# A change to a kernel

A Trainium2 kernel in raw Bass. Each change is traced through the code before it is run; then its result is given, and at the end why.

## The inputs

From the reference program:

~~~python
D_MODEL = 2048
BATCH = 1
SEQ = 256
DEPTH = 1
EPS = 1e-6
NSA_HEAD_DIM = 128
NSA_HEADS = D_MODEL // 256
NSA_KV_GROUPS = 2
NSA_HPG = NSA_HEADS // NSA_KV_GROUPS
NSA_WIDTH = NSA_HEADS * NSA_HEAD_DIM
NSA_KV_WIDTH = NSA_KV_GROUPS * NSA_HEAD_DIM
CMP_BLOCK = 32
CMP_STRIDE = 16
SLC_BLOCK = 64
SLC_TOPK = 16
WINDOW = 512
Q_BLOCK = 128
SEL_BIG = 1e6
RWKV_HEAD_DIM = 64
RWKV_HEADS = D_MODEL // 128
RWKV_WIDTH = RWKV_HEADS * RWKV_HEAD_DIM
W_RANK = 64
A_RANK = 64
G_RANK = 160
LNX_EPS = 64e-5
NSA_COLS = NSA_WIDTH + 6 * NSA_KV_WIDTH + 3 * NSA_HEADS
RWKV_COLS = 3 * RWKV_WIDTH + W_RANK + A_RANK + G_RANK
IN_COLS = NSA_COLS + RWKV_COLS
MIX_WIDTH = NSA_WIDTH + RWKV_WIDTH
MEM_TOKENS = 256
MEM_HEADS = 4
MEM_HEAD_DIM = D_MODEL // MEM_HEADS
N_GROUPS = 4
EXPERTS_PER_GROUP = 8
N_EXPERTS = N_GROUPS * EXPERTS_PER_GROUP
TOP_K_INNER = 2
EXPERT_FF = 256
kernel_name = "hymba_nsa_rwkv7_hiermoe_layer"
~~~

The reference program's inputs, by name, type and shape:

~~~text
x: float32 [1, 256, 2048]
mem: float32 [1, 256, 2048]
ln1_g: float32 [1, 2048]
w_in: float32 [1, 2048, 5944]
cmp_pos_k: float32 [1, 32, 128]
cmp_w1_k: float32 [1, 4096, 128]
cmp_w2_k: float32 [1, 128, 128]
cmp_pos_v: float32 [1, 32, 128]
cmp_w1_v: float32 [1, 4096, 128]
cmp_w2_v: float32 [1, 128, 128]
nsa_norm_g: float32 [1, 1024]
rwkv_mu: float32 [1, 3360]
rwkv_w0: float32 [1, 1024]
rwkv_w_up: float32 [1, 64, 1024]
rwkv_a0: float32 [1, 1024]
rwkv_a_up: float32 [1, 64, 1024]
rwkv_g_up: float32 [1, 160, 1024]
rwkv_k_k: float32 [1, 1024]
rwkv_k_a: float32 [1, 1024]
rwkv_r_k: float32 [1, 16, 64]
rwkv_lnx_g: float32 [1, 1024]
rwkv_lnx_b: float32 [1, 1024]
w_out: float32 [1, 2048, 2048]
ln_mem_g: float32 [1, 2048]
ln2_g: float32 [1, 2048]
wq_mem: float32 [1, 2048, 2048]
wk_mem: float32 [1, 2048, 2048]
wv_mem: float32 [1, 2048, 2048]
wo_mem: float32 [1, 2048, 2048]
ln3_g: float32 [1, 2048]
router_group_w: float32 [1, 2048, 4]
router_group_b: float32 [1, 4]
router_expert_w: float32 [1, 2048, 32]
router_expert_b: float32 [1, 32]
moe_w_gate: float32 [1, 32, 2048, 256]
moe_w_up: float32 [1, 32, 2048, 256]
moe_w_down: float32 [1, 32, 256, 2048]
lnf_g: float32 [2048]
~~~

## The kernel

This version passes the check below. Parts that the changes do not touch are left out, as marked.

~~~python
from contextlib import ExitStack
import concourse.bass as bass
from concourse import mybir
F32 = mybir.dt.float32
F32R = mybir.dt.float32r
I32 = mybir.dt.int32
ALU = mybir.AluOpType
ACT = mybir.ActivationFunctionType
AX = mybir.AxisListType
P = 128
T, D = 256, 2048
NT = T // P
NC = D // P
EPS = 1e-6
HD = 128
NH, NG = 8, 2
# ... lines 17 to 20 left out
CH = 64
# ... lines 22 to 27 left out
NGR, EPG, NE, FF = 4, 8, 32, 256
CAP = P
UC = 256
# ... lines 31 to 34 left out
class Progress:
    def __init__(self, sem, steps):
        self.sem, self.steps, self.n = sem, list(steps), 0
        self.value = {k: i + 1 for i, k in enumerate(self.steps)}
        assert len(self.value) == len(self.steps)
    def at(self, key):
        return self.sem, self.value[key]
    def mark(self, key):
        assert self.steps[self.n] == key, (self.steps[self.n], key)
        self.n += 1
        return self.sem, 1
def decoder_layer(nc, x_in, mem, ln1_g, w_in, cmp_pos_k, cmp_w1_k, cmp_w2_k, cmp_pos_v, cmp_w1_v,
# ... lines 47 to 51 left out
    with ctx:
        def sem(name):
            return ctx.enter_context(nc.semaphore(name))
        ARENA = 52992
        FIXED = 25280
        arenas = [ctx.enter_context(nc.sbuf_tensor("arena_fixed", [P, FIXED], F32)),
                  ctx.enter_context(nc.sbuf_tensor("arena_phases", [P, ARENA - FIXED], F32))]
# ... lines 59 to 65 left out
            def take(self, *dims):
                n = 1
                for d in dims:
                    n *= d
                assert self.at + n <= self.end, (self.at, n, self.end)
                k = int(self.at >= FIXED)
                assert k or self.at + n <= FIXED
                v = arenas[k][:, self.at - k * FIXED:self.at + n - k * FIXED]
                self.at += n
                if len(dims) == 1:
                    return v
                names = "abcde"[:len(dims)]
                kw = {c: d for c, d in zip(names[1:], dims[1:])}
                return v.rearrange(f"p ({' '.join(names)}) -> p {' '.join(names)}", **kw)
        UN = NC * UC
        fixed = Region(0, FIXED)
        ring = fixed.take(RING, UN)
        hT_at = fixed.at
        hT = fixed.take(NC, T)
        concat_at = fixed.at
        concatT = fixed.take(NC, T)
        ident = fixed.take(P)
        bd64 = fixed.take(P)
        prm = fixed.take(2 * P)
# ... lines 90 to 95 stand in the diff
        start = FIXED
        MEM_SLOT = 3
        x_slot = ring[:, 0, :].rearrange("p (t d) -> p t d", t=NT)
        r1 = Region(start, ARENA)
        qT = r1.take(NH, T)
        kvc = r1.take(4, T)
        ksw = r1.take(4, T)
        vsw = r1.take(2, NT, 256)
# ... lines 104 to 126 left out
        X = r1.take(2, 2, 4, CH)
        AM = r1.take(2, 4, CH)
        Ps = r1.take(2, 4, CH)
        S = r1.take(2, 2, CH)
# ... lines 131 to 134 left out
        vm = r2.take(NT, D)
# ... lines 136 to 145 left out
        pr = r2.take(2, 2 * T + 16)
        pT = r2.take(2, 5, P)
        ya = r2.take(NT, NH * HD)
# ... lines 149 to 151 left out
        mem_slot = ring[:, MEM_SLOT, :].rearrange("p (t d) -> p t d", t=NT)
        r3 = Region(keep2, ARENA)
        r3b = Region(start, ARENA)
        xn = r3b.take(NT, D)
        assert r3b.at <= nsa_end
        x = r3.take(NT, D)
# ... lines 158 to 161 left out
        oT = concatT
        qmT = xn.rearrange("p t d -> p (t d)").rearrange("p (c t) -> p c t", t=T)
# ... lines 164 to 168 left out
        h3 = (over("h3_hi", concat_at, NT, D), over("h3_lo", start, NT, D))
# ... lines 170 to 172 left out
        lnb, rw, rb = late.take(D), late.take(NC, 36), late.take(36)
        r5.at = -(-r5.at // 8) * 8
# ... lines 175 to 182 left out
        G = take_over("gather_onehots", NT, P)
        Gt = take_over("scatter_onehots", NT, P)
# ... lines 185 to 198 left out
        lnf = ring[:, 0, 0:D]
# ... lines 200 to 216 left out
        count_i = ctx.enter_context(nc.sbuf_tensor("visit_counts", [P, 4], I32))
        def slot(s):
            return ring[:, s, :]
        def unit_kc(s):
            return slot(s).rearrange("p (c n) -> p c n", n=UC)
# ... lines 222 to 232 left out
        def wcols(w, c0):
            return w[:, :, c0:c0 + UC]
# ... lines 235 to 237 left out
        def rkv(g):
            for j in range(3):
                units.append((("rkv", g, j), win, R0 + j * RW + g * UC))
# ... lines 241 to 260 left out
        for i in range(8):
            units.append((("mk", i), wkm, i * UC))
        for i in range(8):
            units.append((("mv", i), wvm, i * UC))
# ... lines 265 to 270 left out
        NLU = D // UC
        n_before = loop_first + NLU * len(LOOPS)
        assert index["mem"] % RING == MEM_SLOT
        NLT = NLU * len(LOOPS)
        assert NLU % 2 == 0
# ... lines 276 to 295 left out
        order = {u: n for n, u in enumerate(proj)}
        last_in = [u for u in proj if u < index["w1k"]][-1]
        TOKMAJOR = {("vs", 0), ("vw", 0)} | {("mv", i) for i in range(8)}
        pe_proj = Progress(sem("pe_projected"), proj)
        act_proj = Progress(sem("act_projection_copied"), proj)
        pool_c = Progress(sem("pool_constants"), ["clear", "ident", "masks", "nsa", "moe"])
        pe_c = Progress(sem("pe_params"), ["prm"])
        dve_c = Progress(sem("dve_params"), ["prm", "mixm", "gds"])
        act_c = Progress(sem("act_params"), ["tm"])
        LV = range(1, 6)
        pe_rw = Progress(sem("pe_rwkv"), [
            k for g in range(NGRP) for k in
            [("wa", g), ("ss", g), ("bon", g), ("G", g, 0), ("G", g, 1), ("AK", g)]
            + [k for lv in LV for k in [("P", g, lv), ("X", g, lv, 0), ("X", g, lv, 1)][:None if lv < 5 else 1]
               + [("X", g, 5, 1)] * (lv == 5) + {1: [("trb", g)], 2: [("trv", g)]}.get(lv, [])]
# ... lines 311 to 313 left out
        act_rw = Progress(sem("act_rwkv"), [
# ... lines 315 to 318 left out
        dve_rw = Progress(sem("dve_rwkv"), [
            k for g in range(NGRP) for k in
            [("mix", g), ("kx2", g), ("D", g), ("ssm", g), ("bon", g), ("hat", g), ("tI", g), ("G", g, 0),
             ("G", g, 1), ("AK", g)]
            + [("X", g, lv, i) for lv in LV for i in range(2) if lv < 5 or i]
            + [k for c in range(NCH) for k in
               ([("Us", g, c), ("S", g, c)] if c < NCH - 1 else [("Us", g, c)])]
            + [("yc", g), ("ve", g), ("out", g)]])
        pool_rw = Progress(sem("pool_rwkv"), [
# ... lines 328 to 338 stand in the diff
        NHT = len(HT)
        pe_a = Progress(sem("pe_nsa"), ["h", "kv"] + [
            k for i in range(NHT + 2) for k in
            ([("s", i)] if i < NHT else []) + ([("t", i - 1)] if 0 < i <= NHT else [])
            + ([("o", i - 2)] if i > 1 else [])])
        dve_a = Progress(sem("dve_nsa"), ["cube", "gelu", "kcmp"] + [
            k for i in range(NHT + 1) for k in
            ([("m", i)] if i < NHT else []) + ([("p", i - 1)] if i > 0 else [])])
        act_a = Progress(sem("act_nsa"), ["hc", "th"] + [
# ... lines 348 to 350 left out
        pool_a = Progress(sem("pool_nsa"), ["blk"])
        pe_loop = sem("pe_loop")
# ... lines 353 to 355 left out
        out_loop = sem("loop_copied")
        pe_m = Progress(sem("pe_mem"), [k for h in range(MH) for k in
                                        [("s", h, 0), ("s", h, 1), ("t", h), ("o", h)]])
        dve_m = Progress(sem("dve_mem"), [k for h in range(MH) for k in
                                          [("m", h, 0), ("m", h, 1), ("p", h, 0), ("p", h, 1)]])
        act_m = Progress(sem("act_mem"), [k for h in range(MH) for k in
                                          [("e", h, 0), ("e", h, 1), ("t", h), ("o", h)]])
        pe_r = Progress(sem("pe_router"), ["logits", "pos", "cnt"])
        dve_r = Progress(sem("dve_router"), ["h3lo", "gd", "m2", "routed", "posm", "most", "ovi"])
        act_r = Progress(sem("act_router"), ["h3hi", "ge", "e2"])
# ... lines 366 to 380 left out
        def freed(u):
            key = units[u][0]
            if key == "x":
                return pe_n.at(("n1", 7))
            if key == "mem":
                return pe_n.at(("nm", 7))
# ... lines 387 to 393 left out
        def flat(ap):
            return ap.rearrange("p a b -> p (a b)")
        block = ctx.enter_context(nc.Block())
        @block.sync
        def _(sp):
            def load(u):
# ... lines 400 to 406 left out
                if key in ("x", "mem"):
                    src = (x_in if key == "x" else mem)[0].rearrange("(t p) d -> p t d", p=P)
                    dst = slot(s).rearrange("p (t d) -> p t d", t=NT)
                elif key in ("w1k", "w1v"):
                    w1 = (cmp_w1_k if key == "w1k" else cmp_w1_v)[0]
                    src = w1.rearrange("(l d) f -> d l f", d=HD)
# ... lines 413 to 464 left out
            for n, (_, w) in enumerate(LOOPS):
                wv_ = w.rearrange("(c p) n -> p c n", p=P)
                if n == 0:
                    for s in range(2):
                        sp.wait_ge(*freed(loop_first - RING + s))
                        sp.dma_start(unit_kc(s), wv_[:, :, s * UC:s * UC + UC]).then_inc(loop_full[s], 16)
                    sp.wait_ge(*pe_n.at(("na", 3)))
                    sp.dma_start(x, x_in[0].rearrange("(t p) d -> p t d", p=P)).then_inc(s_x, 16)
                def load_looped(i, s):
                    sp.wait_ge(loop_lo, 4 * i + 2 * (NLU * n + s - 1))
                    sp.dma_start(unit_kc(s), wv_[:, :, bass.ds((2 * i + s) * UC, UC)]).then_inc(loop_full[s], 16)
                if n == 2:
# ... lines 477 to 479 left out
                    sp.dma_start(lnb, ln3_g[0].partition_broadcast(P)).then_inc(s_late, 16)
# ... lines 481 to 484 left out
                with sp.Fori(int(n != 1), NLU // 2) as i:
                    for s in range(2):
                        load_looped(i, s)
            def moe_load(expert, j):
                if j < 2:
                    for gu, src in enumerate((moe_w_gate, moe_w_up)):
                        w = src[0, bass.ds(expert, 1)].rearrange("e (p c) n -> p (e c) n", p=P)
                        sp.dma_start(raw_gu(j)[:, gu], w[:, j * (NC // 2):j * (NC // 2) + NC // 2, :])\
                            .then_inc(moe_full[j], 16)
                else:
                    w = moe_w_down[0, bass.ds(expert, 1)]
                    sp.dma_start(raw[:, j, :].rearrange("p (c n) -> p c n", n=D),
# ... lines 497 to 506 left out
            sp.wait_ge(pe_loop, NLT)
# ... lines 508 to 518 left out
            last = sp.value_load(count_i[0:1, 2:3], min_val=0, max_val=NGR - 1)
# ... lines 520 to 524 left out
            moe_load(last * EPG + EPG - 1, 2)
            moe_split(nov * (BH * EPG) + BH * NE)
            sp.dma_start(lnf, lnf_g.partition_broadcast(P)).then_inc(s_late, 16)
            sp.wait_ge(*dve_n.at(("nf", "out")))
# ... lines 529 to 531 left out
        def _(pe):
            def project(u, m):
                key = units[u][0]
                b, s, half, c = bank[order[u] % 2], u % RING, m // NC, m % NC
                if m == 0:
# ... lines 537 to 539 left out
                    if order[u] >= 2:
                        pe.wait_ge(*act_proj.at(proj[order[u] - 2]))
                    if key == ("mk", 0):
                        pe.wait_ge(*dve_n.at(("nm", "out", 7)))
                w = unit_kc(s)
                st, en = c == 0, c == NC - 1
                if key in TOKMAJOR:
                    mm = pe.matmul(b[:, half * UC:half * UC + UC], hT[:, c, half * P:half * P + P], w[:, c, :],
                                   start=st, stop=en)
                elif key == "misc" and half == 0:
                    mm = pe.matmul(b[:, 0:T], w[:, c, 0:P], hT[:, c, :], start=st, stop=en)
                elif key == "misc":
                    mm = pe.matmul(b[0:64, T:2 * T], w[:, c, P:P + 64], hT[:, c, :], start=st, stop=en)
                elif key == "misc2" and half == 0:
                    mm = pe.matmul(b[0:32, 0:T], w[:, c, 32:64], hT[:, c, :], start=st, stop=en)
                elif key == "misc2":
                    mm = pe.matmul(b[:, T:T + 24], hT[:, c, 0:P], w[:, c, 0:24], start=st, stop=en)
                else:
                    mm = pe.matmul(b[:, half * T:half * T + T], w[:, c, half * P:half * P + P], hT[:, c, :],
                                   start=st, stop=en)
                if m == 2 * NC - 1:
                    if key == "misc":
                        for c in range(NC):
                            mm = pe.matmul(bank[3][0:64, 0:T], w[:, c, P + 64:2 * P], hT[:, c, :],
                                           start=c == 0, stop=c == NC - 1)
                    if key == "misc2":
                        for c in range(NC):
                            mm = pe.matmul(bank[2][:, T:T + 24], hT[:, c, P:2 * P], w[:, c, 0:24],
# ... lines 568 to 576 stand in the diff
                        cc = 4 * c4 + j
                        mm = pe.transpose(bank[4 + f % 4][:, j * P:j * P + P], src[:, tt, cc * P:cc * P + P], ident)
                    mm.then_inc(*pe_n.mark((name, f)))
            pe.wait_ge(s_prm, 16 * 18)
            pe.wait_ge(*pool_c.at("ident"))
            pe.transpose(bank[2][:, 0:P], tA[:, 0, 0:P], ident)
            pe.transpose(bank[2][:, P:2 * P], tB[:, 0, 0:P], ident).then_inc(*pe_c.mark("prm"))
            norm_transposes("n1", x_slot, 8)
            pe.wait_ge(*dve_n.at(("n1", "out", 7)))
# ... lines 586 to 588 left out
            for g in range(NGRP):
# ... lines 590 to 622 left out
                for tt in range(NT):
# ... lines 624 to 633 left out
                for tt in range(NT):
# ... lines 635 to 640 left out
                for lv in LV:
# ... lines 642 to 644 left out
                    else:
                        pe.wait_ge(*pool_rw.at(("AM", g, lv)))
                        pe.wait_ge(*dve_rw.at(("X", g, lv - 1, 0)))
                    for k in range(8):
                        for r in HEADS:
                            mm = pe.matmul(b2(2, 8)[r, k, :], AM[r, k // 4, k % 4, :], X[r, 0, k // 4, k % 4, :],
# ... lines 651 to 654 left out
                    if lv > 1:
                        pe.wait_ge(*dve_rw.at(("X", g, lv - 1, 1)))
                    if lv < 5:
                        for k in range(8):
                            for r in HEADS:
                                mm = pe.matmul(b2(5, 8)[r, k, :], X[r, 1, k // 4, k % 4, :], Ps[r, k // 4, k % 4, :],
                                               start=True, stop=True)
                        mm.then_inc(*pe_rw.mark(("X", g, lv, 0)))
                    for k in range(8):
                        for r in HEADS:
                            mm = pe.matmul(b2(7, 8)[r, k, :], Ps[r, k // 4, k % 4, :], X[r, 1, k // 4, k % 4, :],
                                           start=True, stop=True)
                    mm.then_inc(*pe_rw.mark(("X", g, lv, 1)))
                    gap()
                    if lv == 1:
                        pe.wait_ge(*dve_rw.at(("AK", g)))
                        for tt in range(NT):
# ... lines 672 to 687 left out
                for c in range(NCH):
# ... lines 689 to 692 left out
                    else:
                        pe.wait_ge(*dve_rw.at(("X", g, 5, 1)))
# ... lines 695 to 706 left out
                    for pi in range(2):
                        for r in HEADS:
                            mm = pe.matmul(bank[3][r, pi * CH:pi * CH + CH], X[r, 1, tt, 2 * c2 + pi, :], Zs[r, pi, :],
# ... lines 710 to 760 left out
            norm_transposes("nm", mem_slot, 8)
            pe.wait_ge(*dve_n.at(("nm", "out", 7)))
# ... lines 763 to 792 left out
            def nsa_transposes(i):
                h, tt = HT[i]
                pe.wait_ge(*dve_a.at(("p", i)))
                if i:
                    pe.wait_ge(*act_a.at(("t", i - 1)))
                p_ = pr[:, i % 2]
# ... lines 799 to 803 left out
            def nsa_values(i):
                h, tt = HT[i]
                pe.wait_ge(*act_a.at(("t", i)))
                if i:
                    pe.wait_ge(*act_a.at(("o", i - 1)))
# ... lines 809 to 829 left out
            norm_transposes("na", ya, 4)
            pe.wait_ge(*act_proj.at(proj[-1]))
            pe.wait_ge(*dve_n.at(("na", "out", 3)))
            pe.nop().then_inc(out_loop, 2)
            PASSES = ((0, 0), (0, 1), (1, 0))
            def looped(n, lhs_tok, src):
                with pe.Fori(0, NLU // 2) as i:
                    for s in range(2):
                        pe.wait_ge(out_loop, n * NLU + s + 1 + 2 * i)
                        for h in range(2):
                            pe.wait_ge(loop_lo, 4 * i + 2 * (NLU * n + s) + h + 1)
                            for half in range(2):
                                b = bank[2 * s + half][:, 0:UC]
                                for c in range(NC // 2):
                                    cc = NC // 2 * h + c
                                    for k, (x_, y_) in enumerate(PASSES):
                                        flags = dict(start=cc + k == 0, stop=cc == NC - 1 and k == 2)
                                        if lhs_tok:
                                            mm = pe.matmul(b, src[x_][:, cc, half * P:half * P + P],
                                                           lspl[2 * s + h][:, y_, c * UC:c * UC + UC], **flags)
                                        else:
                                            at = c * UC + half * P
                                            mm = pe.matmul(b, lspl[2 * s + h][:, y_, at:at + P], src[x_][:, cc, :],
                                                           **flags)
                        mm.then_inc(pe_loop, 1)
            pe.wait_ge(src_lo, 2)
            looped(0, True, (over_hT, over_concat))
            norm_transposes("n2", xn, 8)
            pe.wait_ge(src_lo, 10)
            looped(1, False, (over_concat, over_hT))
            for h in range(MH):
                for tt in range(NT):
                    if h == 0 and tt == 0:
                        pe.wait_ge(out_loop, 2 + 2 * NLU)
# ... lines 864 to 872 left out
                for mt in range(2):
                    for tt in range(NT):
# ... lines 875 to 888 left out
            norm_transposes("n3", xn, 8)
            pe.wait_ge(*dve_n.at(("n3", "out", 7)))
            for tt in range(NT):
                for c in range(NC):
                    mm = pe.matmul(bank[2][:, tt * 64:tt * 64 + 36], hT[:, c, tt * P:tt * P + P], rw[:, c, :],
# ... lines 894 to 900 left out
            for tt in range(NT):
                mm = pe.matmul(bank[2][:, 128:128 + NGR], ones, goh[:, tt, :], start=tt == 0, stop=tt == 1)
            mm.then_inc(*pe_r.mark("cnt"))
            def gather(n, again):
# ... lines 905 to 907 left out
                for tt in range(NT):
# ... lines 909 to 911 left out
                for f in range(4):
                    if f >= 2:
                        pe.wait_ge(dve_hs, 4 * n + f - 1)
                    for j in range(4):
                        c = 4 * f + j
                        for tt in range(NT):
# ... lines 918 to 922 left out
            def onehots(n, again):
                if again:
                    pe.wait_ge(dve_sc, 8 * n)
                for tt in range(NT):
# ... lines 927 to 995 left out
            nov = pe.value_load(count_i[0:1, 0:1], min_val=0, max_val=1)
            with pe.If(nov > 0):
                group(NGR)
            last = nov * EPG + (NE - 1)
            hidden_transposes(last)
            down(last, False, True, tail=True)
            scatter(nov + (NGR - 1))
        @block.scalar
# ... lines 1004 to 1017 stand in the diff
                i = order[u] % 2
                if key == "misc":
                    nc.scalar.copy(zraw[:, 0, 1:T + 1], bank[i][:, 0:T])
                    nc.scalar.copy(zraw[0:64, 1, 1:T + 1], bank[i][0:64, T:2 * T])
                    ins = nc.scalar.copy(zraw[0:64, 2, 1:T + 1], bank[3][0:64, 0:T])
                elif key == "misc2":
                    nc.scalar.copy(zraw[0:32, 3, 1:T + 1], bank[i][0:32, 0:T])
                    A(gates[:, 0, :], bank[i][:, T:T + 24], ACT.Tanh, scale=0.5)
                    ins = A(gates[:, 1, :], bank[2][:, T:T + 24], ACT.Tanh, scale=0.5)
# ... lines 1027 to 1029 left out
                else:
                    j = key[1]
                    if key[0] == "mv":
                        dst = vm[:, :, j * UC:j * UC + UC]
# ... lines 1034 to 1042 left out
            sumsq("n1", x_slot, D, flat(hT)[:, 0:D])
# ... lines 1044 to 1048 left out
            A(wad[0:64, 0, :], z[0:64, 1, :], ACT.Tanh)
            A(gds[:, 0, :], z[:, 0, :], ACT.Tanh, scale=0.5)
            A(gds[0:32, 1, :], z[0:32, 3, :], ACT.Tanh, scale=0.5).then_inc(*act_c.mark("tm"))
            for u in first[2:]:
                copy_out(u)
            for g in range(NGRP):
# ... lines 1055 to 1064 left out
                for pi in range(2):
                    cw, ca = 2 * g + pi, 8 + 2 * g + pi
                    A(tA[:, pi, :], b2(2)[:, pi, :], ACT.Tanh, bias=prm2[:, cw:cw + 1], scale=0.5)
                    ins = A(tB[:, pi, :], b2(3)[:, pi, :], ACT.Tanh, bias=prm2[:, ca:ca + 1], scale=0.5)
                ins.then_inc(*act_rw.mark(("th", g)))
                gap()
                act.wait_ge(*dve_rw.at(("D", g)))
                A(flat(tE), flat(tD), ACT.Exp, scale=-KAPPA)
                A(flat(tH), flat(tD), ACT.Exp, scale=KAPPA)
                A(flat(tA), flat(tA), ACT.Exp, scale=-KAPPA)
                A(em, tC.rearrange("p a (c t) -> p a c t", t=CH)[:, :, :, CH // 2 - 1], ACT.Exp, scale=-KAPPA)\
                    .then_inc(*act_rw.mark(("exp", g)))
                act.wait_ge(*dve_rw.at(("ssm", g)))
                A(flat(tG), flat(tG), ACT.Sqrt).then_inc(*act_rw.mark(("sq1", g)))
# ... lines 1079 to 1081 left out
                for lv in LV:
# ... lines 1083 to 1086 left out
                    if lv == 1:
                        act.wait_ge(*pe_rw.at(("trb", g)))
                        for tt in range(NT):
# ... lines 1090 to 1097 left out
                for c in range(NCH):
                    act.wait_ge(*pe_rw.at(("Z", g, c)))
                    nc.scalar.copy(flat(Zs), bank[2][:, 0:P]).then_inc(*act_rw.mark(("Zs", g, c)))
# ... lines 1101 to 1105 left out
                nc.scalar.copy(flat(tA), bank[7][:, :]).then_inc(*act_rw.mark(("ys", g)))
# ... lines 1107 to 1109 left out
                A(flat(tG), flat(tG), ACT.Sqrt).then_inc(*act_rw.mark(("sq2", g)))
# ... lines 1111 to 1113 left out
            sumsq("nm", mem_slot, D, flat(kmT)[:, 0:D])
            act.wait_ge(*pe_a.at("h"))
            for i in range(2):
                ins = nc.scalar.copy(hc[:, i, 0:2 * NCMP], bank[2 + i][:, 0:2 * NCMP])
            ins.then_inc(*act_a.mark("hc"))
            act.wait_ge(*dve_a.at("cube"))
            A(hc3[:, :, 0:2 * NCMP], hc2[:, :, 0:2 * NCMP], ACT.Tanh, scale=0.7978845608028654)\
                .then_inc(*act_a.mark("th"))
            cur2 = [0]
            def gap2(n):
                old, cur2[0] = cur2[0], min(cur2[0] + n, 32 * len(mem_units))
# ... lines 1125 to 1130 stand in the diff
                    nk = P * (tt + 1)
                    act.wait_ge(*dve_a.at(("m", i)))
                    if i >= 2:
                        act.wait_ge(*pe_a.at(("t", i - 2)))
                    p_, s_, m_, a_ = pr[:, i % 2], sm[:, i % 2], mxs[:, i % 2], sums[:, i % 2]
                    A(p_[:, 2 * T:2 * T + NCMP], s_[:, 2 * T:2 * T + NCMP], ACT.Exp, bias=m_[:, 0:1], scale=SC)
                    for j in range(2):
                        ins = A(p_[:, j * T:j * T + nk], s_[:, j * T:j * T + nk], ACT.Exp, bias=m_[:, 1 + j:2 + j],
                                scale=SC, accum_out=a_[:, 1 + j:2 + j])
                    ins.then_inc(*act_a.mark(("e", i)))
                    gap2(FILL2)
                if 0 < i <= NHT:
                    h, tt = HT[i - 1]
                    nk = P * (tt + 1)
                    act.wait_ge(*pe_a.at(("t", i - 1)))
                    if i >= 3:
                        act.wait_ge(*pe_a.at(("o", i - 3)))
                    t_ = pT[:, (i - 1) % 2]
                    nc.scalar.copy(flat(t_[:, 0:4]).rearrange("p (a b) -> p a b", a=2)[:, :, 0:nk], b2(5)[:, :, 0:nk])
                    nc.scalar.copy(t_[0:NCMP, 4, :], bank[6][0:NCMP, 0:P]).then_inc(*act_a.mark(("t", i - 1)))
                    gap2(FILL2)
                if i > 1:
# ... lines 1153 to 1158 stand in the diff
            def activations_hi(dst, src, c0, c1):
                nc.scalar.copy(dst[:, c0:c1, :], src[:, c0:c1, :]).then_inc(src_hi, 1)
            def loop_weights(at, s):
# ... lines 1162 to 1170 stand in the diff
                                                 bank[2 * s + half][:, 0:UC].unsqueeze(1))
                        ins.then_inc(out_loop, 1)
                    if weights:
                        loop_weights(2 * i + n * NLU + 2, s)
# ... lines 1175 to 1189 stand in the diff
                o = (slice(None), slice(4 * c4, 4 * c4 + 4), slice(tt * P, tt * P + P))
                nc.scalar.copy(over_concat[o], hT[o]).then_inc(src_hi, 1)
            loop_stream(1, out_copy=True)
            for h in range(MH):
                for tt in range(NT):
                    act.wait_ge(*dve_m.at(("m", h, tt)))
                    if h:
                        act.wait_ge(*pe_m.at(("t", h - 1)))
                    A(mp[:, tt, :], bank[2 + tt][:, 0:T], ACT.Exp, bias=mst[:, tt, 1:2], scale=MHD ** -0.5,
                      accum_out=mst[:, tt, 2:3]).then_inc(*act_m.mark(("e", h, tt)))
                act.wait_ge(*pe_m.at(("t", h)))
                nc.scalar.copy(flat(mpT[:, h % 2]), bank[4][:, :]).then_inc(*act_m.mark(("t", h)))
                act.wait_ge(*pe_m.at(("o", h)))
                for j in range(2):
# ... lines 1204 to 1212 stand in the diff
            act.wait_ge(*dve_r.at("m2"))
            A(e2, m2, ACT.Exp).then_inc(*act_r.mark("e2"))
            def gathered(n):
                for f in range(4):
                    act.wait_ge(pe_hs, 4 * n + f + 1)
                    nc.scalar.copy(hs[0][:, 4 * f:4 * f + 4, :], b2(3 - f % 2, 4)).then_inc(act_hs, 1)
            def weights(E, off, tail=False):
                n = half_unit(E, off)
# ... lines 1221 to 1227 left out
            def tanh(E, parity, done):
                act.wait_ge(pe_hu, done)
                A(thm, bank[parity][:, 0:FF], ACT.Tanh, scale=0.5).then_inc(act_th, 1)
# ... lines 1231 to 1276 left out
            last = nov * EPG + (NE - 1)
            weights(last, 0, tail=True)
            hidden(last)
            weights(last, 1, tail=True)
            for q in range(4):
                down(nov + (NGR - 1), q, half_unit(last, 2))
            act.wait_ge(dve_sc, nov * 8 + 8 * NGR)
            sumsq("nf", x, D, slot(1)[:, 0:D])
        @block.vector
        def _(dve):
# ... lines 1287 to 1293 stand in the diff
                for tt in range(NT):
                    if gain is None:
                        ins = V.tensor_scalar(dst[:, tt, 0:n], src[:, tt, 0:n], rms_r[:, tt:tt + 1], None, ALU.mult)
                    else:
                        o = dst[:, tt, 0:n]
                        if order is by_partition:
# ... lines 1300 to 1305 stand in the diff
            def norm_out(name, dst, gcol, then=None):
                nf = fills[name]
                for f in range(nf):
                    tt, c4 = divmod(f, nf // 2)
                    dve.wait_ge(*pe_n.at((name, f)))
                    o = dst[:, 4 * c4:4 * c4 + 4, tt * P:tt * P + P]
                    if gcol is None:
                        ins = V.tensor_copy(o, b2(4 + f % 4, 4))
                    else:
                        g_ = prm[:, gcol + 4 * c4:gcol + 4 * c4 + 4].unsqueeze(2)
                        ins = V.tensor_tensor(o, b2(4 + f % 4, 4), bc(g_, 4, P), ALU.mult)
                    ins.then_inc(*dve_n.mark((name, "out", f)))
                    if then and f:
                        then(f - 1)
                if then:
                    then(nf - 1)
            dve.wait_ge(*pe_c.at("prm"))
            link(V.tensor_copy(prm, bank[2][:, 0:2 * P]))
            V.tensor_scalar(prm2[:, 0:16], prm[:, c_w0:c_w0 + 16], 0.5, None, ALU.mult)
# ... lines 1325 to 1331 stand in the diff
                                     ALU.subtract))
                for j in range(n):
                    ins = V.scalar_tensor_tensor(out=dst[j], in0=tmp[0:rows, j, :], scalar=prm[0:rows, mucol + j:mucol + j + 1],
                                                 in1=zraw[0:rows, i + j, 1:T + 1], op0=ALU.mult, op1=ALU.add)
                return ins
            dve.wait_ge(*act_proj.at(index["misc2"]))
            link(shift_mix([z[:, 0, :]], 0, 1, P, c_mu + 26, tC))
            link(shift_mix([z[0:64, 1, :]], 1, 1, 64, c_mu + 24, tC))
            link(shift_mix([wad[0:64, 1, :]], 2, 1, 64, c_mu + 25, tC))
# ... lines 1341 to 1346 left out
            for g in range(NGRP):
# ... lines 1348 to 1360 left out
                V.tensor_scalar(flat(tB), flat(tB), 0.5, 0.5, ALU.mult, ALU.add)
                link(V.tensor_scalar(flat(tA), flat(tA), 0.5, 0.5, ALU.mult, ALU.add))
# ... lines 1363 to 1368 left out
                V.tensor_tensor(tA, tD, tA, ALU.subtract).then_inc(*dve_rw.mark(("D", g)))
                dve.wait_ge(*pe_rw.at(("ss", g)))
                V.tensor_scalar(flat(tG), bank[4][:, :], 1e-24, None, ALU.max).then_inc(*dve_rw.mark(("ssm", g)))
                dve.wait_ge(*act_rw.at(("sq1", g)))
                link(V.reciprocal(flat(tG), flat(tG)))
# ... lines 1374 to 1392 left out
                m2_ = bc(flat(M2).unsqueeze(1), 4, P)
                def masked(dst, b):
                    return V.tensor_tensor(dst.rearrange("p a b c -> p a (b c)"), b2(b, 4), m2_, ALU.mult)
                for tt in range(NT):
                    dve.wait_ge(*pe_rw.at(("G", g, tt)))
                    masked(AB[:, tt], 2 + 2 * tt)
                    link(V.tensor_tensor(X[:, 0, tt], b2(5 + 2 * tt, 8)[:, 0:4, :], bc(M0.unsqueeze(1), 4, CH), ALU.mult))
                    V.tensor_tensor(X[:, 0, tt], X[:, 0, tt], bc(id64.unsqueeze(1), 4, CH), ALU.add)\
# ... lines 1401 to 1405 left out
                for lv in LV:
                    for i in range(2):
                        if lv == 5 and i == 0:
                            continue
                        dve.wait_ge(*pe_rw.at(("X", g, lv, i)))
                        if lv > 1:
                            dve.wait_ge(*dve_rw.at(("X", g, lv - 1, i)))
                        elif i:
                            dve.wait_ge(*pool_rw.at(("X0", g, 1)))
                        o = X[:, i].rearrange("p a b c -> p (a b c)")
                        V.tensor_tensor(o, o, bank[5 + 2 * i][:, :], ALU.add).then_inc(*dve_rw.mark(("X", g, lv, i)))
                for c in range(NCH):
                    dve.wait_ge(*pe_rw.at(("U", g, c)))
                    V.tensor_copy(flat(Us), bank[3][:, 0:P]).then_inc(*dve_rw.mark(("Us", g, c)))
# ... lines 1420 to 1429 left out
                link(V.scalar_tensor_tensor(out=flat(tB), in0=bank[6][:, :], scalar=-1.0 / CH, in1=flat(tA),
# ... lines 1431 to 1433 left out
                V.tensor_scalar(flat(tG), bank[4][:, :], 1.0 / CH, LNX_EPS, ALU.mult, ALU.add)\
                    .then_inc(*dve_rw.mark(("ve", g)))
                dve.wait_ge(*act_rw.at(("sq2", g)))
                link(V.reciprocal(flat(tG), flat(tG)))
                link(V.tensor_tensor(tB, tB, tG, ALU.mult))
                for pi in range(2):
                    ins = V.tensor_scalar(tB[:, pi, :], tB[:, pi, :], col(c_lg + 2 * g + pi), col(c_lb + 2 * g + pi),
                                          ALU.mult, ALU.add)
                link(ins)
# ... lines 1443 to 1449 stand in the diff
            link(V.tensor_tensor(hc2v, hcv, hcv, ALU.mult))
            link(V.tensor_scalar(hc2v, hc2v, 0.044715, 1.0, ALU.mult, ALU.add))
            V.tensor_tensor(hc2v, hc2v, hcv, ALU.mult).then_inc(*dve_a.mark("cube"))
            norm_out("nm", hT, c_lnm)
            dve.wait_ge(*act_a.at("th"))
            link(V.scalar_tensor_tensor(out=hcv, in0=hc3v, scalar=1.0, in1=hcv, op0=ALU.add, op1=ALU.mult))
            V.tensor_scalar(hcv, hcv, 0.5, None, ALU.mult).then_inc(*dve_a.mark("gelu"))
            dve.wait_ge(*pe_a.at("kv"))
            V.tensor_copy(kcmp[:, 0:2 * NCMP], bank[4][:, 0:2 * NCMP])
            V.tensor_copy(flat(vcmp)[0:NCMP], bank[5][0:NCMP, 0:2 * P]).then_inc(*dve_a.mark("kcmp"))
            SC = HD ** -0.5
            dve.wait_ge(*pool_c.at("nsa"))
            for i in range(NHT + 1):
                if i < NHT:
# ... lines 1464 to 1468 left out
                    if i >= 2:
                        dve.wait_ge(*act_a.at(("e", i - 2)))
# ... lines 1471 to 1473 left out
                    V.tensor_reduce(m_[:, 0:1], s_[:, 2 * T:2 * T + NCMP], AX.X, ALU.max)
                    link(V.tensor_reduce(m_[:, 1:3], s2, AX.X, ALU.max))
                    V.tensor_scalar(m_[:, 0:3], m_[:, 0:3], -SC, None, ALU.mult).then_inc(*dve_a.mark(("m", i)))
                if i > 0:
# ... lines 1478 to 1480 left out
                    p_, a_, c_ = pr[:, b], sums[:, b], coef[:, b]
                    pc = p_[:, 2 * T:2 * T + NCMP]
                    dve.wait_ge(*act_a.at(("e", i - 1)))
                    link(V.tensor_tensor(pc, pc, maskc[:, tt, 0:NCMP], ALU.mult))
                    link(V.tensor_reduce(a_[:, 0:1], pc, AX.X, ALU.add))
# ... lines 1486 to 1493 left out
            def activations_lo(dst, src, hi, o, count):
                dve.wait_ge(src_hi, count)
                V.tensor_tensor(dst[o], src[o], hi[o].bitcast(F32), ALU.subtract).then_inc(src_lo, 1)
            def loop_weights(at, s):
                for h in range(2):
                    dve.wait_ge(loop_hi, 2 * at + 2 * s + h + 1)
                    sl = lspl[2 * s + h]
                    V.tensor_tensor(sl[:, 1, :], slot(s)[:, h * HU:h * HU + HU],
# ... lines 1502 to 1508 stand in the diff
            loop_weights(0, 1)
            def loop_stream(n, residual=True, last=False):
                def step(i, s, weights):
                    if residual:
                        dve.wait_ge(pe_loop, 2 * i + n * NLU + s + 1)
                        for tt in range(NT):
                            xs = x[:, tt, bass.ds((2 * i + s) * UC, UC)]
                            ins = V.tensor_tensor(xs, xs, bank[2 * s + tt][:, 0:UC], ALU.add)
                        ins.then_inc(out_loop, 1)
                    if weights:
                        loop_weights(2 * i + n * NLU + 2, s)
                with dve.Fori(0, NLU // 2 - int(last)) as i:
                    for s in range(2):
                        step(i, s, True)
                if last:
                    for s in range(2):
# ... lines 1525 to 1531 stand in the diff
                activations_lo(over_hT, hT, over_concat, o, 3 + f)
            norm_out("n2", hT, c_ln2, then=split_n2)
            loop_stream(1, residual=False)
            def output_lo(h):
                dve.wait_ge(*act_m.at(("o", h)))
                for j in range(2):
                    o = (everything, slice(4 * h + 2 * j, 4 * h + 2 * j + 2), everything)
                    ins = V.tensor_tensor(over_hT[o], b2(5 + j), over_concat[o].bitcast(F32), ALU.subtract)
                ins.then_inc(src_lo, 1)
            for h in range(MH):
                for tt in range(NT):
                    dve.wait_ge(*pe_m.at(("s", h, tt)))
                    link(V.tensor_reduce(mst[:, tt, 0:1], bank[2 + tt][:, 0:T], AX.X, ALU.max))
                    V.tensor_scalar(mst[:, tt, 1:2], mst[:, tt, 0:1], -MHD ** -0.5, None, ALU.mult)\
                        .then_inc(*dve_m.mark(("m", h, tt)))
                for tt in range(NT):
                    dve.wait_ge(*act_m.at(("e", h, tt)))
                    link(V.reciprocal(mst[:, tt, 3:4], mst[:, tt, 2:3]))
                    V.tensor_scalar(mp[:, tt, :], mp[:, tt, :], mst[:, tt, 3:4], None, ALU.mult)\
                        .then_inc(*dve_m.mark(("p", h, tt)))
                if h:
                    output_lo(h - 1)
# ... lines 1554 to 1560 stand in the diff
            dve.wait_ge(*pool_c.at("moe"))
            dve.wait_ge(*pe_r.at("logits"))
            TT = V.tensor_tensor
            def first_only(dst, eq, w):
                n = w.shape[-1]
                link(TT(dst, eq, bc(w.unsqueeze(1), 2, n), ALU.mult))
                link(V.tensor_reduce(rtop, dst, AX.X, ALU.max))
                link(TT(dst, dst, bc(rtop.unsqueeze(2), 2, n), ALU.is_equal))
            link(TT(lg, bank[2][:, 0:2 * 64].rearrange("p (a b) -> p a b", a=2)[:, :, 0:36],
                    bc(rb.unsqueeze(1), 2, 36), ALU.add))
            link(V.tensor_reduce(rmax, lg[:, :, 0:NGR], AX.X, ALU.max))
            TT(gd_, lg[:, :, 0:NGR], bc(rmax.unsqueeze(2), 2, NGR), ALU.subtract).then_inc(*dve_r.mark("gd"))
            dve.wait_ge(*act_r.at("ge"))
            link(V.tensor_reduce(pg, ge, AX.X, ALU.add))
# ... lines 1575 to 1580 left out
            link(V.tensor_reduce(d8, tmp, AX.X, ALU.add))
            link(V.tensor_reduce(rmax, d8, AX.X, ALU.max))
# ... lines 1583 to 1585 left out
            link(V.scalar_tensor_tensor(out=flat(d8), in0=flat(o1), scalar=BIG, in1=flat(d8), op0=ALU.mult, op1=ALU.add))
            V.tensor_reduce(m2, d8, AX.X, ALU.max).then_inc(*dve_r.mark("m2"))
# ... lines 1588 to 1600 left out
            for t in range(NT):
# ... lines 1602 to 1617 left out
            link(V.tensor_reduce(rtop, geq, AX.X, ALU.add))
# ... lines 1619 to 1621 left out
            link(V.tensor_reduce(comb[:, :, NE:], tmp, AX.X, ALU.add))
            link(TT(otmp4, oflag, kval, ALU.mult))
            link(V.tensor_reduce(osum[:, 0:1], oflag, AX.X, ALU.add))
            link(V.tensor_reduce(osum[:, 1:2], otmp4, AX.X, ALU.add))
# ... lines 1626 to 1655 left out
            def hidden_values(E, parity, e):
                dve.wait_ge(act_th, E + 1)
                V.tensor_copy(wc1, wcol[:, bass.ds(e, 1)])
# ... lines 1659 to 1706 left out
            last = nov * EPG + (NE - 1)
            weights(last, 0, tail=True)
            hidden(last)
            weights(last, 1, tail=True)
# ... lines 1711 to 1718 left out
            norm("nf", x, x, D, gain=lnf).then_inc(*dve_n.mark(("nf", "out")))
        @block.gpsimd
        def _(pool):
# ... lines 1722 to 1756 left out
            for tt in range(NT):
# ... lines 1758 to 1762 left out
            for g in range(NGRP):
# ... lines 1764 to 1768 left out
                for tt in range(NT):
                    pool.wait_ge(*dve_rw.at(("G", g, tt)))
                    link(G_.tensor_tensor(X[:, 1, tt], AB[:, tt, :, 0, :], bc(MTk[:, 0, :].unsqueeze(1), 4, CH), ALU.mult))
                    G_.tensor_tensor(X[:, 1, tt], X[:, 1, tt], bc(id64.unsqueeze(1), 4, CH), ALU.add)\
                        .then_inc(*pool_rw.mark(("X0", g, tt)))
                    level(1, tt, tt + 1).then_inc(*pool_rw.mark(("AM", g, 1, tt)))
                for lv in LV[1:]:
                    pool.wait_ge(*pe_rw.at(("P", g, lv - 1)))
                    level(lv, 0, NT).then_inc(*pool_rw.mark(("AM", g, lv)))
# ... lines 1778 to 1788 left out
            for tt in range(NT):
# ... lines 1790 to 1792 left out
            pool.wait_ge(pe_loop, NLT)
# ... lines 1794 to 1806 left out
            def onehots(n):
# ... lines 1808 to 1811 left out
                else:
                    pool.wait_ge(pe_gt, n)
                    carry(0)
                    G_.tensor_copy(ccol, comb[:, :, bass.ds(n * EPG, EPG)])
                    G_.tensor_copy(pcol, posm[:, :, bass.ds(n, 1)]).then_inc(pool_mc, 1)
                    pool.wait_ge(pool_mc, n + 1)
                    carry(1)
                for tt in range(NT):
# ... lines 1820 to 1831 left out
_OUTS = [((1, T, D), "float32")]
# ... lines 1833 to 1850 left out
~~~

## The check

Each version is built for the chip and then run in the instruction-level simulator with its race detector on. The run must end, and the outputs must be finite and agree with the reference within bounds. A version can fail by a data race, a semaphore race, a deadlock, NaN or inf, wrong values, a read of memory that it has not written, or a refusal by the build. The simulator fills memory that was never written with NaN and refuses most reads of bytes that still belong to an earlier tile. The race detector takes semaphore waits and drains, with what follows from them, as order. Queue order serves between TensorE's matmuls and transposes, except in the row-tile case below; on another engine it does not order a compute instruction's write after an earlier compute instruction's read, whatever the distance. It also counts as data races, when nothing orders them, two engines on one PSUM bank and 32-partition quadrant, reads included; two matmuls from different row tiles of one tiling mode into one bank and quadrant; and two Pool instructions in which different Q7 cores both read or both write the same 16 partitions, the cores being counted from each operand's start partition. A wait on an engine's compute instruction covers its earlier compute instructions. Most reads of SBUF or PSUM bytes last written under another tensor's name are refused, padding included.

## Change 1, to the kernel above

~~~diff
--- before.py
+++ after.py
@@ -90,6 +90,7 @@
         prm2 = fixed.take(25)
         rms_s = fixed.take(2)
         rms_r = fixed.take(2)
+        rms_p = fixed.take(2, 8)
         gates = fixed.take(2, 24)
         maskc = fixed.take(2, 16)
         biasc = fixed.take(2, 16)
@@ -328,11 +329,13 @@
             k for g in range(NGRP) for k in
             [("X0", g, 0), ("AM", g, 1, 0), ("X0", g, 1), ("AM", g, 1, 1)]
             + [("AM", g, lv) for lv in LV if lv > 1]])
+        SUMMED = {"na": 16, "n2": 32, "n3": 48}
+        squared = sem("act_squared")
         NORMS = ("n1", "nm", "na", "n2", "n3")
         fills = {k: (4 if k == "na" else 8) for k in NORMS}
-        act_n = Progress(sem("act_norm"), [k for n in NORMS + ("nf",) for k in [(n, "sq"), (n, "sqrt")]])
+        act_n = Progress(sem("act_norm"), [k for n in NORMS + ("nf",) for k in ([] if n in SUMMED else [(n, "sq")]) + [(n, "sqrt")]])
         dve_n = Progress(sem("dve_norm"), [k for n in NORMS for k in
-                                           [(n, "var"), (n, "xn")] + [(n, "out", f) for f in range(fills[n])]]
+                                           [(n, "var"), (n, "xn", 0), (n, "xn", 1)] + [(n, "out", f) for f in range(fills[n])]]
                          + [("nf", "var"), ("nf", "out")])
         pe_n = Progress(sem("pe_norm"), [(n, f) for n in NORMS for f in range(fills[n])])
         HT = [(h, tt) for h in range(NH) for tt in range(NT)]
@@ -568,9 +571,10 @@
                                            start=c == 0, stop=c == NC - 1)
                     mm.then_inc(*pe_proj.mark(u))
             def norm_transposes(name, src, nf):
-                pe.wait_ge(*dve_n.at((name, "xn")))
                 for f in range(nf):
                     tt, c4 = divmod(f, nf // 2)
+                    if c4 == 0:
+                        pe.wait_ge(*dve_n.at((name, "xn", tt)))
                     if f >= 4:
                         pe.wait_ge(*dve_n.at((name, "out", f - 4)))
                     for j in range(4):
@@ -1004,14 +1008,16 @@
         def _(act):
             act_self_ = Chain(act, act_self)
             A = nc.scalar.activation
+            def root(name):
+                act.wait_ge(*dve_n.at((name, "var")))
+                A(rms_s, rms_r, ACT.Sqrt).then_inc(*act_n.mark((name, "sqrt")))
             def sumsq(name, src, n, junk):
                 for tt in range(NT):
                     ins = A(junk, src[:, tt, 0:n], ACT.Square, accum_out=rms_s[:, tt:tt + 1])
                     if tt == 0:
                         act_self_(ins)
                 ins.then_inc(*act_n.mark((name, "sq")))
-                act.wait_ge(*dve_n.at((name, "var")))
-                A(rms_s, rms_r, ACT.Sqrt).then_inc(*act_n.mark((name, "sqrt")))
+                root(name)
             def copy_out(u):
                 key = units[u][0]
                 act.wait_ge(*pe_proj.at(u))
@@ -1125,6 +1131,7 @@
                 for j in range(old // 32, cur2[0] // 32):
                     copy_out(mem_units[j])
             SC = HD ** -0.5
+            junk = flat(concatT)[:, 0:UC]
             for i in range(NHT + 2):
                 if i < NHT:
                     h, tt = HT[i]
@@ -1153,6 +1160,9 @@
                     h, tt = HT[i - 2]
                     act.wait_ge(*pe_a.at(("o", i - 2)))
                     nc.scalar.copy(ya[:, tt, h * P:h * P + P], bank[7][:, 0:P]).then_inc(*act_a.mark(("o", i - 2)))
+                    act.wait_ge(*act_a.at(("o", i - 2)))
+                    A(junk[:, 0:P], ya[:, tt, h * P:h * P + P], ACT.Square, accum_out=rms_p[:, tt, h:h + 1])\
+                        .then_inc(squared, 1)
                     gap2(FILL2)
             gap2(32 * len(mem_units))
             act.wait_ge(*act_a.at(("o", NHT - 1)))
@@ -1162,9 +1172,17 @@
                 act.wait_ge(loop_full[s], 8 * at + 16)
                 for h in range(2):
                     nc.scalar.copy(lspl[2 * s + h][:, 0, :], slot(s)[:, h * HU:h * HU + HU]).then_inc(loop_hi, 1)
+            def squares(i, s, n):
+                act.wait_ge(out_loop, n * NLU + s + 3 + 2 * i)
+                for tt in range(NT):
+                    A(flat(hT)[:, 0:UC], x[:, tt, bass.ds((2 * i + s) * UC, UC)], ACT.Square,
+                      accum_out=rms_p[:, tt, bass.ds(2 * i + s, 1)]).then_inc(squared, 1)
             def loop_stream(n, out_copy=False, last=False):
                 def step(i, s, weights):
-                    act.wait_ge(pe_loop, 2 * i + n * NLU + s + 1)
+                    if out_copy:
+                        act.wait_ge(pe_loop, 2 * i + n * NLU + s + 1)
+                    else:
+                        squares(i, s, n)
                     if out_copy:
                         for half in range(2):
                             ins = nc.scalar.copy(qmT[:, bass.ds(4 * i + 2 * s + half, 1), :],
@@ -1175,15 +1193,17 @@
                 with act.Fori(0, NLU // 2 - int(last)) as i:
                     for s in range(2):
                         step(i, s, True)
+                if last:
+                    for s in range(2):
+                        step(NLU // 2 - 1, s, False)
             activations_hi(over_hT, concatT, NC // 2, NC)
-            sumsq("na", ya, NH * HD, pr.rearrange("p a b -> p (a b)")[:, 0:NH * HD])
+            root("na")
             loop_weights(0, 0)
             act.wait_ge(*dve_n.at(("na", "out", 3)))
             activations_hi(over_hT, concatT, 0, NC // 2)
             loop_weights(0, 1)
             loop_stream(0)
-            act.wait_ge(out_loop, 2 + NLU)
-            sumsq("n2", x, D, flat(hT)[:, 0:D])
+            root("n2")
             for f in range(8):
                 tt, c4 = divmod(f, 4)
                 act.wait_ge(*dve_n.at(("n2", "out", f)))
@@ -1204,9 +1224,8 @@
                     ins = nc.scalar.copy(over_concat[:, 4 * h + 2 * j:4 * h + 2 * j + 2, :], b2(5 + j))
                 ins.then_inc(*act_m.mark(("o", h)))
             loop_stream(2, last=True)
-            act.wait_ge(out_loop, 2 + 3 * NLU)
-            sumsq("n3", x, D, flat(hT)[:, 0:D])
-            act.wait_ge(*dve_n.at(("n3", "xn")))
+            root("n3")
+            act.wait_ge(*dve_n.at(("n3", "xn", 1)))
             nc.scalar.copy(h3[0][:, :, :], xn).then_inc(*act_r.mark("h3hi"))
             act.wait_ge(*dve_r.at("gd"))
             A(ge, gd_, ACT.Exp).then_inc(*act_r.mark("ge"))
@@ -1287,7 +1306,11 @@
             link = Chain(dve, dve_self)
             V = nc.vector
             def norm(name, src, dst, n, gain=None, order=lambda ap: ap):
-                dve.wait_ge(*act_n.at((name, "sq")))
+                if name in SUMMED:
+                    dve.wait_ge(squared, SUMMED[name])
+                    link(V.tensor_reduce(rms_s, rms_p, AX.X, ALU.add))
+                else:
+                    dve.wait_ge(*act_n.at((name, "sq")))
                 V.tensor_scalar(rms_r, rms_s, 1.0 / n, EPS, ALU.mult, ALU.add).then_inc(*dve_n.mark((name, "var")))
                 dve.wait_ge(*act_n.at((name, "sqrt")))
                 link(V.reciprocal(rms_r, rms_s))
@@ -1300,6 +1323,8 @@
                             o = o.rearrange("q (c p) -> q c p", p=P)
                         ins = V.scalar_tensor_tensor(out=o, in0=order(src[:, tt, 0:n]), scalar=rms_r[:, tt:tt + 1],
                                                      in1=order(gain), op0=ALU.mult, op1=ALU.mult)
+                    if name != "nf":
+                        ins.then_inc(*dve_n.mark((name, "xn", tt)))
                 return ins
             def by_partition(ap):
                 return ap.rearrange("q (p c) -> q c p", c=NC)
@@ -1325,7 +1350,7 @@
             link(V.tensor_scalar(prm2[:, 16:24], prm[:, c_ka:c_ka + 8], -1.0, 1.0, ALU.mult, ALU.add))
             V.tensor_copy(prm2[:, 24:25], prm2[:, 23:24])\
                 .then_inc(*dve_c.mark("prm"))
-            norm("n1", x_slot, x_slot, D).then_inc(*dve_n.mark(("n1", "xn")))
+            norm("n1", x_slot, x_slot, D)
             norm_out("n1", hT, c_ln1)
             def shift_mix(dst, i, n, rows, mucol, tmp):
                 link(V.tensor_tensor(tmp[0:rows, 0:n], zraw[0:rows, i:i + n, 0:T], zraw[0:rows, i:i + n, 1:T + 1],
@@ -1443,7 +1468,7 @@
                 link(V.tensor_tensor(tB, tB, tI, ALU.add))
                 V.tensor_tensor(concatT[:, 8 + 2 * g:10 + 2 * g, :], tB, b2(5), ALU.mult)\
                     .then_inc(*dve_rw.mark(("out", g)))
-            norm("nm", mem_slot, mem_slot, D).then_inc(*dve_n.mark(("nm", "xn")))
+            norm("nm", mem_slot, mem_slot, D)
             dve.wait_ge(*act_proj.at(last_in))
             hcv, hc2v, hc3v = (t[:, :, 0:2 * NCMP] for t in (hc, hc2, hc3))
             dve.wait_ge(*act_a.at("hc"))
@@ -1502,7 +1527,7 @@
                                     sl[:, 0, :].bitcast(F32), ALU.subtract).then_inc(loop_lo, 1)
             everything = slice(None)
             activations_lo(over_concat, concatT, over_hT, (everything, slice(NC // 2, NC), everything), 1)
-            norm("na", ya, ya, NH * HD).then_inc(*dve_n.mark(("na", "xn")))
+            norm("na", ya, ya, NH * HD)
             norm_out("na", concatT, c_nsa)
             loop_weights(0, 0)
             activations_lo(over_concat, concatT, over_hT, (everything, slice(0, NC // 2), everything), 2)
@@ -1525,7 +1550,7 @@
                         step(NLU // 2 - 1, s, False)
             dve.wait_ge(s_x, 16)
             loop_stream(0)
-            norm("n2", x, xn, D).then_inc(*dve_n.mark(("n2", "xn")))
+            norm("n2", x, xn, D)
             def split_n2(f):
                 tt, c4 = divmod(f, 4)
                 o = (everything, slice(4 * c4, 4 * c4 + 4), slice(tt * P, tt * P + P))
@@ -1554,7 +1579,7 @@
             output_lo(MH - 1)
             loop_stream(2, last=True)
             dve.wait_ge(s_late, 80)
-            norm("n3", x, xn, D, gain=lnb, order=by_partition).then_inc(*dve_n.mark(("n3", "xn")))
+            norm("n3", x, xn, D, gain=lnb, order=by_partition)
             norm_out("n3", hT, None)
             dve.wait_ge(*act_r.at("h3hi"))
             V.tensor_tensor(h3[1][:, :, :], xn, h3[0][:, :, :].bitcast(F32), ALU.subtract).then_inc(*dve_r.mark("h3lo"))
~~~

### Trace

1. The hunks, in order.
 - `fixed` gains `rms_p` [P, 2, 8].
 - `SUMMED` and semaphore `squared` appear; `act_norm` loses "sq" for three norms; `dve_norm` splits "xn" per token tile.
 - `norm_transposes` waits per tile, at `c4 == 0`.
 - `root` is split out of `sumsq`.
 - The NSA loop gets junk in `concatT`, a self wait and a Square into `rms_p`.
 - `squares` is added; the ACT step waits on `out_loop` instead of `pe_loop` where it has no copy; a tail is added for `last`.
 - `root("na")`, `root("n2")`, `root("n3")` replace three `sumsq` calls and two `out_loop` waits.
 - `norm` on DVE reduces `rms_p` and marks "xn" per tile; the callers lose their marks.

2. Space, in floats of `fixed`. `MEM_SLOT = 3` needs at least four ring slots: 4 x 4096 = 16384. `hT` and `concatT` add 8192, giving 24576. `ident`, `bd64`, `prm` add 512: 25088. Then 25 + 2 + 2 + 16 + 48 + 32 + 32 = 157: 25245. The limit is 25280, so 140 bytes per partition remain. It fits.

3. Does `squared` reach the constants? NSA: i = 2 to 17 gives 16 increments. Loop 0: 4 trips x 2 steps x 2 tiles = 16, total 32. Loop 2: 3 trips give 12, and the tail with i = 3 gives 4, total 48. These match 16, 32, 48. Every column is written for each norm: heads 0 to 7, or blocks 0 to 7.

4. Is the `out_loop` threshold right? PE adds 2, then each step adds 1. `n * NLU + s + 3 + 2 * i` is 3 for the first step of loop 0, 8 for a middle step (i = 2, s = 1) and 10 for its last; 19 to 26 in loop 2. Each equals the value after DVE's add of that same block. DVE waits for `pe_loop` of the step before adding, so the removed `pe_loop` wait, which guarded `lspl` against PE's reads, still holds by transitivity. DVE increments `out_loop` before it waits for `loop_hi`, so no cycle appears.

5. `rms_s` and `rms_p` between DVE and ACT: DVE waits for `squared`, reduces, links, writes `rms_r` and marks "var"; ACT roots after "var"; DVE waits for "sqrt". The next Square into `rms_p` follows an `out_loop` increment that DVE issues after its linked reduce. Ordered.

6. Split "xn". The mark order `xn 0`, `xn 1`, then the "out" keys matches `norm` followed by `norm_out`. PE reads tile 0 after `xn 0` while DVE writes tile 1: different bytes. ACT's `h3[0]` copy waits for `xn 1`. "nf" keeps its own mark. Closed.

7. NSA junk: each Square writes `concatT` floats 0 to 127. Are two Squares ordered? Before Square i - 2, ACT waits for its own copy `("o", i - 2)`, issued after the previous Square; a wait on an engine's compute instruction covers its earlier compute instructions. The same wait orders the read of `ya`. `norm_out("na", concatT, ...)` comes after DVE's wait for 16. RWKV's printed writes to `concatT` are chunks 8 and up. Closed.

8. Loop junk within one step: `for tt in range(NT): A(flat(hT)[:, 0:UC], ...)` issues two Squares that write the same 256 floats of `hT`, with no wait between them. Is that write after write ordered? The Trainium skill (PSUM page) calls ScalarE's queue strict FIFO, but the check takes only waits and drains as order outside TensorE. In `sumsq`, the two Squares into one `junk` have `act_self_(ins)` between them, although their sources and `accum_out` columns differ. The two softmax `A(p_...)` calls with different outputs have no such link, so the accumulator is not its reason. The new pair lacks that link: an unordered write pair on `hT` floats 0 to 255.

9. Who else uses those bytes during the loop? `looped(0, True, (over_hT, over_concat))` has PE read `src[x_][:, cc, ...]` for cc = 0 to 15 in all eight steps. The definition of `over_hT` stands in lines left out. The printed uses point to `hT`'s bytes: `hT_at` is recorded beside `concat_at`, and `activations_lo(over_hT, hT, over_concat, o, 3 + f)` writes `over_hT[o]` from `hT[o]`, the same in-place split as `over_concat` from `concatT`. The old n2 junk in `hT` came only after `out_loop` 2 + NLU, when loop 0 was finished.

10. On that layout, floats 0 to 255 are chunk 0. Take step 0. PE finishes it, `pe_loop` = 1, and DVE raises `out_loop` to 3. PE's step 1 asks only `out_loop` 2, already given by its own nop, and `loop_lo` 3 and 4, filled from the weights preloaded by `loop_weights(0, 1)`. So PE may read `over_hT[:, 0, :]` for step 1 while ACT's Squares of step 0 write chunk 0. No wait of ACT covers PE's step 1: `out_loop` 3 implies only `pe_loop` 1. That is a read and a write on two engines that nothing orders.

11. Later steps. PE's step 2 needs `loop_lo` 5, which DVE raises after `loop_hi` from ACT, after the Squares. It is therefore ordered after them and would read squares in place of normalized activations, last written under `hT`: wrong values or a refused read. Loop 2 has the same junk; `output_lo` fills `over_hT` with the low part of its input, so the same hazard recurs.

12. Between steps the junk writes are ordered: ACT's `loop_hi` at step k precedes DVE's add of step k + 1, and hence `out_loop` for it. So step 8's pair is confined to the two tiles of one step.

13. Weighing. Counts, thresholds, space and the norm handshakes close. Two unordered accesses meet in the first trip of loop 0: the junk pair on ACT, and ACT's junk against PE's step 1 operand read. The refused or corrupted read of step 2 comes later, behind those. The forecast is a data race on `hT`'s first chunk.

Verdict before the run: it fails with a data race (chance of passing: 4 in 100).

### Result

The version failed with a data race.

~~~text
RaceCondition: Single-core race (core 0)
WRITE(arena_fixed) without proper synchronization with prior op READ(act_over_hT_67) which is PE instruction #3511, but this WRITE is only synchronized with PE instructions through #3509.
Prior Instruction I-4359 :  PE Matmult out=[dt.float32@bank2_set:[[512, 128], [1, 256]]] in=[dt.float32r@loop_split2_65_set+2048:[[4096, 128], [1, 256]], dt.float32r@act_over_hT_67_set:[[4096, 128], [1, 128]]] start_tensor_calc=False stop_tensor_calc=False tile_size=(128, 128) tile_position=(0, 0) 
Current Instruction I-7183 : ACT Activation out=[dt.float32@arena_fixed_set+16384:[[25280, 128], [1, 256]], dt.float32@arena_fixed_set:R[Activation_tmp_7181][[25280, 128], [1, 1]]] in=[dt.float32@arena_phases_set:R[Activation_tmp_7175][[27712, 128], [1, 256]], 0, 1, 0] func=ActivationFunctionType.Square  update:S[act_squared]++1
~~~

## Trying a fix

Step 10 found this fault. READ `act_over_hT_67`, PE #3511, is step 1's read (`bank2`: `s` = 1, `half` = 0); the WRITE at offset 16384 is step 0's Square, covered through #3509. The repair needs junk outside `hT` and, with no wait added, separate also per tile (step 8) and per `s`.

~~~diff
--- before.py
+++ after.py
@@ -1176,5 +1176,5 @@
                 act.wait_ge(out_loop, n * NLU + s + 3 + 2 * i)
                 for tt in range(NT):
-                    A(flat(hT)[:, 0:UC], x[:, tt, bass.ds((2 * i + s) * UC, UC)], ACT.Square,
+                    A(bank[4 + 2 * s + tt][:, 0:UC], x[:, tt, bass.ds((2 * i + s) * UC, UC)], ACT.Square,
                       accum_out=rms_p[:, tt, bass.ds(2 * i + s, 1)]).then_inc(squared, 1)
             def loop_stream(n, out_copy=False, last=False):
~~~

`looped` uses banks 0 to 3, so banks 4 to 7 are idle then. Each `(s, tt)` gets its own bank, which also parts the last two steps of loop 2, where no `loop_hi` lies between the Squares. Reuse one trip later is ordered through `loop_hi` and `out_loop`; the next transposes wait for `squared`. No SBUF is added. A second fault in the loops or in a left-out use of these banks remains possible. Chance of passing: 84 in 100.

The patched version passed the check.

The run bears out that the junk in `hT` was the reported fault; the patched version was not run on a chip. The patch cures the fault: PE's operands stay intact, and no wait is added. It gives up banks 4 to 7 as scratch space in loops 0 and 2 and keeps the whole change. `xn`, which `norm` fills after each of these loops, would likely serve too, though other uses of its bytes may stand in lines left out. The run did not test the separation by tile and by `s` alone.

## Why change 1 failed

The rule is the check's: two accesses to the same bytes on two engines, at least one of them a write, need a wait or a drain between them, or what follows from these. Before the change, the junk in `hT` came after `act.wait_ge(out_loop, 2 + NLU)`, when loop 0 had finished. A chip would be harmed: by the code, later steps read squares in place of activations, even without overlap in time, and the Trainium skill's overview calls unsynced concurrent access a real hazard.

The trace in hindsight. Step 10 decided it. Step 9 rested on the left-out definition of `over_hT`; the message confirms the overlap. Step 2's four ring slots fit the printed offset.

Step 12 is too wide. The last two steps of loop 2 pass `weights` as False, so no `loop_hi` follows the Squares of its s = 0 step, and its s = 1 Squares would write the same junk with no wait on them.

No run settled that pair, nor step 8's two Squares: the message names PE, not an ACT write. The patched version lacks both, since each `(s, tt)` has its own bank. Step 11's wrong operands in step 2 follow from the code but were not run; the patched version lacks them as well.

To carry over. When work that used scratch memory after a loop moves into the loop, check whether another engine still reads or writes those bytes there, including through a second name, and which of its steps the new wait covers.
